# A change to a kernel

A Trainium2 kernel in raw Bass. Each change is traced through the code before it is run; then its result is given, and at the end why.

## The inputs

From the reference program:

~~~python
D_MODEL = 1024
BATCH = 1
SEQ = 256
DEPTH = 2
N_MIXERS = 2
N_SSD = (DEPTH + 1) // 2
N_FOX = DEPTH // 2
EPS = 1e-6
SSD_EXPAND = 2
SSD_D_INNER = SSD_EXPAND * D_MODEL
SSD_HEAD_DIM = 64
SSD_HEADS = SSD_D_INNER // SSD_HEAD_DIM
SSD_GROUPS = 4
SSD_HPG = SSD_HEADS // SSD_GROUPS
SSD_STATE = 128
SSD_CONV = 4
SSD_CHUNK = 128
SSD_CONV_DIM = SSD_D_INNER + 2 * SSD_GROUPS * SSD_STATE
SSD_IN_DIM = SSD_D_INNER + SSD_CONV_DIM + SSD_HEADS
FOX_HEAD_DIM = 64
FOX_HEADS = D_MODEL // FOX_HEAD_DIM
FOX_D = FOX_HEADS * FOX_HEAD_DIM
FOX_IN_DIM = 4 * FOX_D + FOX_HEADS
Q_BLOCK = 128
D_FF = 2816
FFN_CONV = 3
DEPTH_2 = 1
N_META = 16
BLOCK = 128
MLA_HEADS = 8
QK_NOPE = 64
QK_ROPE = 32
V_HEAD = 64
Q_LORA = 256
KV_LORA = 128
ROPE_THETA = 10000.0
MLA_WIDTH = MLA_HEADS * V_HEAD
CONV_CH = 512
CONV_K = 31
CONV_WIDTH = CONV_CH
MIX_WIDTH = MLA_WIDTH + CONV_WIDTH
IN_COLS = 2 * CONV_CH + Q_LORA + KV_LORA + QK_ROPE
N_KEYS = 128
N_EXPERTS = N_KEYS * N_KEYS
PEER_HEADS = 8
def setup_inputs(seed=0):
    out = dict(first_inputs(seed))
    for name, value in second_inputs(seed + 1).items():
        if name != "x":
            out[name + "_2"] = value
    return out
def setup_inputs(seed=0):
    import zlib
    import numpy as np
    out = dict(_drawn_inputs(seed))
    spreads = {}
    factors = {'mix_norm_g': 3.358,
     'ffn_norm_g': 4.5,
     'ssd_conv_b': 3.243,
     'ssd_norm_g': 4.706,
     'fox_q_norm_g': 8.0,
     'fox_k_norm_g': 8.0,
     'ffn_conv_b': 6.569,
     'g_mix_norm_2': 3.02,
     'g_q_2': 5.916,
     'g_kv_2': 3.88,
     'conv_b_2': 3.1,
     'g_conv_ln_2': 13.636,
     'b_conv_ln_2': 13.439,
     'g_out_attn_2': 16.05,
     'g_out_conv_2': 16.586,
     'g_ffn_norm_2': 32.053,
     'g_final_2': 7.969}
    for name, (base, spread) in spreads.items():
        noise = np.random.default_rng([zlib.crc32(name.encode()), seed]).standard_normal(out[name].shape)
        drawn = base * np.exp(spread * noise) if base else spread * noise
        out[name] = __import__('jax').numpy.asarray(drawn.astype(out[name].dtype))
    for name, factor in factors.items():
        out[name] = (out[name] * factor).astype(out[name].dtype)
    return out
~~~

## The kernel

This version passes the check below. Parts that the changes do not touch are left out, as marked.

~~~python
import math
import numpy as np
import concourse.bass as bass
from concourse import mybir
F32 = mybir.dt.float32
F32R = mybir.dt.float32r
BF16 = mybir.dt.bfloat16
U32 = mybir.dt.uint32
I32 = mybir.dt.int32
ACT = mybir.ActivationFunctionType
ALU = mybir.AluOpType
AX = mybir.AxisListType
P = 128
# ... lines 14 to 21 left out
INNER = 2048
GROUPS = 4
STATE = 128
HEADS = 32
HPG = 8
HD = 64
# ... lines 28 to 95 left out
def build(nc, A, out):
# ... lines 97 to 159 left out
    xdt = sb("xdt", [P, NT, INNER])
    dec = [sb("dec0", [P, HPG, P]), sb("dec1", [P, HPG, P], at=xn_at + 8192)]
    xdst = sb("xdst", [P, HPG, HD], at=xn_at + 12288)
# ... lines 163 to 172 left out
    dtv = sb("dtv", [P, 12, NT, HEADS], at=xn_at)
# ... lines 174 to 181 left out
    DA = HD + 2
# ... lines 183 to 203 left out
    mv = sb("mv", [P, 3, MH, HD])
# ... lines 205 to 261 left out
    ps = nc.alloc_psum_tensor("ps", [P, 8, 512], F32)
# ... lines 263 to 280 left out
    def bc(ap, axis, shape):
        return ap.unsqueeze(axis).broadcast_to(shape)
# ... lines 283 to 288 left out
    def sig_a(ins, s):
        signal("a", ins, s)
    def sig_v(ins, s):
        signal("v", ins, s)
# ... lines 293 to 348 left out
    def act_split(act, q, k, g, src, xh_):
        for c in (2 * q, 2 * q + 1):
            ins = nc.scalar.activation(xh_[:, c, :], src(c), ACT.Copy, scale=cols[:, g + c:g + c + 1] if isinstance(g, int) else g[:, c:c + 1])
# ... lines 352 to 358 left out
    def act_norm(act, k, g, pending, xh_=None):
# ... lines 360 to 370 left out
        for q in range(4):
            nc.scalar.activation(h[:, 2 * q:2 * q + 2, :].rearrange("p a b -> p (a b)"), ps[:, 4 + q, :], ACT.Copy).then_inc(h_kept, 1)
# ... lines 373 to 432 left out
    def chain_mark(v, s):
        sig_v(v.memset(stat[:, 127:128], 0.0), s)
    def pe_out(pe, src, nv, u0, done0):
        def fill(n):
            pe.wait_ge(y_ready, 1 if n == 0 else max(3, n // 2 + 1))
# ... lines 438 to 451 left out
    def out_split(v, n, gain, u0, done0, bank=2):
# ... lines 453 to 456 left out
        if gain is None:
            chain_v(v.tensor_copy(oh[:, n % 2], src))
            sig_v(v.tensor_tensor(ol[:, n % 2], src, oh[:, n % 2].bitcast(F32), ALU.subtract), o_ready)
        else:
# ... lines 461 to 466 left out
            sig_v(ins, o_ready)
# ... lines 468 to 472 left out
    def split_hi(act, u, slot, rnd):
        act.wait_ge(raw_in[slot], 16 * rnd)
        act.wait_ge(unit_used, u - 2)
        nc.scalar.activation(hi[slot][:], raw[slot][:], ACT.Copy).then_inc(hi_done, 1)
# ... lines 477 to 484 left out
    cb_mm, xdt_made, row_mm, dec_ready, m_ready, y_mm, yoff_mm = (
        sem(n) for n in ("cb_mm", "xdt_made", "row_mm", "dec_ready", "m_ready", "y_mm", "yoff_mm"))
    xdst_ready, st_mm, st_ready, z_evac, y_added, gated, g_ssq, y_ready = (
        sem(n) for n in ("xdst_ready", "st_mm", "st_ready", "z_evac", "y_added", "gated", "g_ssq", "y_ready"))
# ... lines 489 to 648 left out
    def _(pe):
# ... lines 650 to 657 left out
        def cumsum():
            pe.wait_ge(da_ready, 1)
            for c in range(NT):
                pe.matmul(ps[:, 5, c * HEADS:(c + 1) * HEADS], tri[:], dtv[:, 1, c, :], start=True, stop=True)
            pe.matmul(ps[:, 5, 2 * HEADS:3 * HEADS], ones[:], dtv[:, 1, 0, :], start=True, stop=True)
            for c in range(NT):
                for part in range(3):
                    m = pe.matmul(ps[part * HEADS:(part + 1) * HEADS, 5, (c + 1) * P:(c + 2) * P], dtv[:, 1, c, :], tri[:],
                                  start=True, stop=True)
            m.then_inc(acs_mm, 1)
        def xs_turn(v):
            pe.wait_ge(xbc_silu, 4 + v + 1)
            pe.wait_ge(xs_evac, max(v, 1))
            if v >= 2:
                pe.wait_ge(xdt_made, v - 1)
# ... lines 673 to 690 left out
                    pe_squares(pe, 0, True, True)
                m = three(pe, ps[:, 0, SEQ:2 * SEQ], wh[:, k, P:2 * P], wl[:, k, P:2 * P], xc[:, k, :], xcl[:, k, :],
                          k == 0, k == KC - 1)
            m.then_inc(unit_used, 1)
        def ssd():
            pe.wait_ge(consts, 1)
            for u in range(12):
                if u == 0:
                    first_unit()
                else:
                    unit_wait(pe, u)
                    if u >= 2:
                        pe.wait_ge(xbc_conv, u - 1)
                    pe_a(pe, u % RING, [ps[:, u % 2, 0:SEQ], ps[:, u % 2, SEQ:2 * SEQ]])
                if u == 1:
                    dt_rows()
                if u == 5:
                    cumsum()
                if u == 3:
                    pe.wait_ge(xbc_silu, 2)
                    for g in range(GROUPS):
                        m = pe.transpose(ps[:, 2, g * P:(g + 1) * P], bct[:, g, 0:P], ident[:])
                    m.then_inc(bt_filled, 1)
                if u >= 5:
                    xs_turn(u - 5)
            def z_unit(n):
                unit_wait(pe, U_Z + n)
                if n < 2:
                    pe.wait_ge(xbc_conv, 11 + n)
                else:
                    pe.wait_ge(z_evac, n - 1)
                pe_b(pe, (U_Z + n) % RING, [(ps[:, n % 2, t * 256:(t + 1) * 256], t * P, P) for t in range(NT)])
            def rowbc(i):
                g, c = CORE[i]
                pe.wait_ge(acs_ready, 1)
                if i >= 1:
                    pe.wait_ge(dec_ready, i)
                for q in range(2):
                    pe.matmul(ps[:, 4 + q, :], negm[:, T2 - P:], bc(identb[:], 1, [P, 4, P]), start=True, stop=False)
                    for r in range(4 * q, 4 * q + 4):
                        hd = g * HPG + r
                        m = pe.matmul(ps[:, 4 + q, (r % 4) * P:(r % 4 + 1) * P], head_at[0:3 * HEADS, hd:hd + 1].broadcast_to([3 * HEADS, P]),
                                      sum_rows[0:3 * HEADS, c * P:(c + 1) * P], start=False, stop=r % 4 == 3)
                m.then_inc(row_mm, 1)
            def y_diag(i):
                pe.wait_ge(m_ready, i + 1)
                if i >= 1:
                    pe.wait_ge(y_added, i)
                g, c = CORE[i]
                for r in range(HPG):
                    hd = g * HPG + r
                    m = pe.matmul(ps[:, 6, r * HD:(r + 1) * HD], dec[i % 2][:, r, :], xdt[:, c, hd * HD:(hd + 1) * HD], start=True, stop=True)
                m.then_inc(y_mm, 1)
                if c == 1:
                    pe.wait_ge(st_ready, g + 1)
                    pe.matmul(ps[:, 7, :], bct[:, GROUPS + g, P:2 * P], st_t[:], start=True, stop=True).then_inc(yoff_mm, 1)
            def cb(g):
                for c in range(NT):
                    m = pe.matmul(ps[:, 2, c * P:(c + 1) * P], bct[:, g, c * P:(c + 1) * P],
                                  bct[:, GROUPS + g, c * P:(c + 1) * P], start=True, stop=True)
                m.then_inc(cb_mm, 1)
            z_unit(0)
            xs_turn(7)
            for i, (g, c) in enumerate(CORE):
                rowbc(i)
                if i >= 1:
                    y_diag(i - 1)
                if i == 0:
                    pe.wait_ge(xs_evac, 8)
                    pe.wait_ge(xdt_made, 7)
                if c == 0:
                    cb(g)
                if i < 7:
                    z_unit(i + 1)
                if i == 0:
                    pe.wait_ge(xs_evac, 9)
                    pe.wait_ge(xdt_made, 8)
                if c == 0:
                    pe.wait_ge(xdst_ready, g + 1)
                    if g >= 1:
                        pe.wait_ge(st_ready, g)
                    pe.matmul(ps[:, 3, :], b_tm[:, g, :], xdst[:].rearrange("p a b -> p (a b)"),
                              start=True, stop=True).then_inc(st_mm, 1)
            y_diag(7)
            pe_out(pe, y_tm, 8, U_SOUT, 0)
        def ffn(l, u0):
            b = l * FT
            k = 1 + 2 * l
            def up(j, u, par, slot):
                pe.wait_ge(hi_done, u + 1)
                pe.wait_ge(lo_done, u + 1)
                if not isinstance(j, int) or j >= 2:
                    pe.wait_ge(f_read, j + (b - 1))
                first = isinstance(j, int) and j == 0
                pe_a(pe, slot, [ps[:, par, 0:SEQ], ps[:, par, SEQ:2 * SEQ]], ready=4 * k if first else None,
                     middle=(lambda: pe_squares(pe, k, True, False)) if first else None)
            def down(n, half, u, slot, first_k, last_k):
                pe.wait_ge(hi_done, u + 1)
                pe.wait_ge(lo_done, u + 1)
                pe.wait_ge(f_hid, n * 2 + (b + 2))
                pair = slice(2 * half, 2 * half + 2)
                if first_k:
                    pe.wait_ge(h_kept, 4 * k)
                pe_w(pe, slot, hdh[:, pair], hdl[:, pair], first_k, last_k)
            def turn(i, half, first_k):
                up(i * 2, i * 3 + (u0 - 1), 0, (u0 + 2) % RING)
                up(i * 2 + 1, i * 3 + u0, 1, u0 % RING)
                down(i - 1, 1 - half, i * 3 + (u0 + 1), (u0 + 1) % RING, first_k, False)
            up(0, u0, 0, u0 % RING)
            up(1, u0 + 1, 1, (u0 + 1) % RING)
            turn(1, 1, True)
            turn(2, 0, False)
            with nc.tensor.Fori(1, FT // 4) as q:
                turn(q * 2 + 1, 1, False)
                turn(q * 2 + 2, 0, False)
            down(FT // 2 - 1, 0, u0 + FFN_UNITS - 1, (u0 + FFN_UNITS - 1) % RING, False, True)
        def fox():
            H = FH
            def turn(n):
                if n >= 2:
                    pe.wait_ge(t_evac, n - 1)
                b = (5, 0)[n % 2]
                for t in range(NT):
                    pe.transpose(ps[0:DA, b, t * P:(t + 1) * P], fq[:, t, n, :], ident[:])
                for t in range(NT):
                    m = pe.transpose(ps[0:DA, b, (2 + t) * P:(3 + t) * P], fk[:, t, n, :], ident[:])
                m.then_inc(t_filled, 1)
            def scores(n):
                pe.wait_ge(t_evac, n + 1)
                if n >= 2:
                    pe.wait_ge(s_exp, n - 1)
                b = 2 + n % 2
                qt = qkt[n % 2][:].rearrange("p a b -> p (a b)")
                k0, n0, n1 = SEQ, P, 2 * P
                pe.matmul(ps[:, b, 0:n0], qt[0:DA, 0:P], qt[0:DA, k0:k0 + n0], start=True, stop=False)
                pe.matmul(ps[:, b, 0:n0], identb[:], negm[:, T2 - n0:], start=False, stop=True)
                pe.matmul(ps[:, b, n0:n0 + n1], qt[0:DA, P:2 * P], qt[0:DA, k0:k0 + n1], start=True, stop=False)
                pe.matmul(ps[:, b, n0:n0 + n1], identb[:], negm[:, T2 - n1:], start=False, stop=True).then_inc(s_mm, 1)
            def turn_p(n):
                pe.wait_ge(s_exp, n + 1)
                if n >= 1:
                    pe.wait_ge(pt_evac, n)
                for i in range(3):
                    m = pe.transpose(ps[:, 4, i * P:(i + 1) * P], pr[n % 2][:, i, :], ident[:])
                m.then_inc(pt_filled, 1)
            def values(n):
                pe.wait_ge(pt_evac, n + 1)
                b = 6 + (n // 4) % 2
                if n % 4 == 0 and n >= 8:
                    pe.wait_ge(o_evac, n // 4 - 1)
                r = n % 4
                o = [ps[:, b, (t * 4 + r) * HD:(t * 4 + r + 1) * HD] for t in range(NT)]
                pt = prt[n % 2]
                val = lambda t: fv[:, t, n * HD:(n + 1) * HD]
                pe.matmul(o[0], pt[:, 0, :], val(0), start=True, stop=True)
                pe.matmul(o[1], pt[:, 1, :], val(0), start=True, stop=False)
# ... lines 847 to 912 left out
        def mla():
# ... lines 914 to 1021 left out
            def values(n):
                pe.wait_ge(mpt_evac, n + 1)
                r = n % 4
                o = [ps[:, 6 + n // 4, (t * 4 + r) * HD:(t * 4 + r + 1) * HD] for t in range(NT)]
# ... lines 1026 to 1077 left out
        def routing():
# ... lines 1079 to 1087 left out
            for n in range(NT * PH // 2):
# ... lines 1089 to 1091 left out
                for r in range(2):
                    hd = 2 * q + r
                    m = pe.matmul(ps[:, 2 + n % 2, r * 256:(r + 1) * 256], qp[:, hd, t * P:(t + 1) * P], keys[:, hd, :],
# ... lines 1095 to 1187 left out
    def _(act):
# ... lines 1189 to 1193 left out
        act.wait_ge(pool_c, 3)
        s.activation(dtv[:, 8, 0, 0:1], ones[:, 0:1], ACT.Copy)
        act.wait_ge(gain_loaded, 16)
        for q in range(4):
            act.wait_ge(x_loaded[q], 16)
            act_split(act, q, 0, COLS["mix0"], lambda c: h[:, c, :], xc[:])
        for u in range(RING):
            act.wait_ge(raw_in[u], 16)
            s.activation(hi[u][:], raw[u][:], ACT.Copy).then_inc(hi_done, 1)
            if u < 2:
                for q in (2 * u, 2 * u + 1):
                    act_square(act, q, 0, h[:, 2 * q:2 * q + 2, :].rearrange("p a b -> p (a b)"))
        def softplus_neg(e, l, src, ready, n, e_sem, l_sem):
            act.wait_ge(ready, n)
            sig_a(s.activation(e, src, ACT.Exp, scale=-1.0), e_sem)
            act.wait_ge(e_sem, 1)
            sig_a(s.activation(l, e, ACT.Ln, bias=1.0), l_sem)
        def ssd():
            def xs_out(v):
                act.wait_ge(xs_filled, v + 1)
                sig_a(s.activation(x_tm[:, :, v * 256:(v + 1) * 256],
                             ps[:, 2 + v % 2, :].rearrange("p (a b) -> p a b", a=2), ACT.Copy), xs_evac)
            for u in range(12):
                if u == 3:
                    softplus_neg(dtv[:, 2], dtv[:, 3], dtv[:, 4], dt_abs, 1, dt_e, dt_ln)
                    act.wait_ge(rows_loaded, 16)
                    sig_a(s.activation(dtv[:, 5, 0, :], rows[:, ROWS["alog"]:ROWS["alog"] + HEADS], ACT.Exp), da_exp)
                if u == 7:
                    act.wait_ge(acs_ready, 1)
                    s.activation(dtv[:, 8, 0, :], dtv[:, 7, 0, :], ACT.Exp)
                    sig_a(s.activation(dtv[:, 9], dtv[:, 6], ACT.Exp), acs_e)
                act.wait_ge(xbc_conv, u + 1)
                if u < 4:
                    dst = bct[:, 2 * u:2 * u + 2, :]
                else:
                    v = u - 4
                    if v >= 2:
                        act.wait_ge(xs_filled, v - 1)
                    dst = xsf[v % 2][:]
                sig_a(s.activation(dst, cv[u % 2][:], ACT.Silu), xbc_silu)
                act_after(act, u)
                if u == 4:
                    act.wait_ge(bt_filled, 1)
                    sig_a(s.activation(b_tm[:].rearrange("p a b -> p (a b)"), ps[:, 2, :], ACT.Copy), xs_evac)
                if u >= 5:
                    xs_out(u - 5)
            xs_out(7)
            def z_out(n):
                g = n // 2
                act.wait_ge(unit_used, U_Z + n + 1)
                if n % 2 == 1 and g >= 1:
                    act.wait_ge(gated, 2 * g)
                if n % 2 == 0 and g >= 2:
                    act.wait_ge(gated, 2 * g - 2)
                src = ps[:, n % 2, :].rearrange("p (a b) -> p a b", a=2)
                if n == 0:
                    act.wait_ge(rc_ready, 1)
                for t in range(NT):
                    dst = sz[t][:, 256:512] if n % 2 else first_half(g, t)
                    ins = s.activation(dst, src[:, t, :], ACT.Silu, scale=rc[:, t:t + 1])
                sig_a(ins, z_evac)
                act_after(act, U_Z + n)
            def squares(i):
                g, c = CORE[i]
                act.wait_ge(gated, i + 1)
                sig_a(s.activation(xdst_sq[:], y_tm[:, c, g * 512:(g + 1) * 512], ACT.Square,
                             accum_out=stat[:, 16 + i:17 + i]), g_ssq)
            def exps(i):
                g, c = CORE[i]
                act.wait_ge(row_mm, i + 1)
                if i >= 2:
                    act.wait_ge(y_mm, i - 1)
                for r in range(HPG):
                    hd = g * HPG + r
# ... lines 1268 to 1276 stand in the diff
                sig_a(s.activation(st_t[:], ps[:, 3, :], ACT.Copy), st_ready)
                if g >= 1:
                    squares(2 * g - 2)
                    squares(2 * g - 1)
                exps(2 * g + 1)
                z_out(2 * g + 1)
                if g < GROUPS - 1:
                    z_out(2 * g + 2)
            squares(6)
            squares(7)
            for n in range(7):
                act.wait_ge(unit_used, U_SOUT + n + 1)
                act_after(act, U_SOUT + n)
        xdst_sq = cbm_sq
        def ffn(l, u0):
            act_norm(act, 1 + 2 * l, COLS[f"ffn{l}"], (U_SOUT + 7, U_FOUT + 3)[l])
            b = l * FT
            def silu(j):
                act.wait_ge(f_conv, j + (b + 1))
                s.activation(fcv[:], fcv[:], ACT.Silu).then_inc(f_silu, 1)
            def after(u, slot, rnd):
                act.wait_ge(raw_in[slot], rnd * 16)
                act.wait_ge(unit_used, u - (RING - 1))
                s.activation(hi[slot][:], raw[slot][:], ACT.Copy).then_inc(hi_done, 1)
            silu(0)
            act_after(act, u0)
            silu(1)
            act_after(act, u0 + 1)
            with nc.scalar.Fori(1, FT // 2) as i:
                silu(i * 2)
                n = u0 + 2
                after(i * 3 + n, n % RING, i + (n // RING + 1))
                silu(i * 2 + 1)
                n = u0 + 3
                after(i * 3 + n, n % RING, i + (n // RING + 1))
                n = u0 + 4
                after(i * 3 + n, n % RING, i + (n // RING + 1))
        def fox():
            act.wait_ge(r_add, 5)
            act.dma_start(wf[:], A["w_f"]).then_inc(wf_loaded, 16)
            act_norm(act, 2, COLS["mix1"], U_FFN0 + FFN_UNITS - 1)
            act.dma_start(hm[:], A["meta_t"]).then_inc(meta_loaded, 16)
            def turned(n):
                act.wait_ge(t_filled, n + 1)
                if n >= 2:
                    act.wait_ge(s_mm, n - 1)
                b = (5, 0)[n % 2]
                s.activation(qkt[n % 2][0:DA, 0:2].rearrange("p a b -> p (a b)"), ps[0:DA, b, 0:SEQ], ACT.Copy, scale=gqk[0:DA, 0:1])
                sig_a(s.activation(qkt[n % 2][0:DA, 2:4].rearrange("p a b -> p (a b)"), ps[0:DA, b, SEQ:2 * SEQ], ACT.Copy), t_evac)
            def exps(n):
                act.wait_ge(s_max, n + 1)
                b = 2 + n % 2
                pm, n0, n1 = pr[n % 2][:].rearrange("p a b -> p (a b)"), P, 2 * P
                if n >= 2:
                    act.wait_ge(pt_filled, n - 1)
                st = stat[:, 32:32 + 96]
                mx, sm = st[:, 2 * (n % 4):2 * (n % 4) + 2], st[:, 16 + 2 * n:16 + 2 * n + 2]
                s.activation(pm[:, 0:n0], ps[:, b, 0:n0], ACT.Exp, bias=mx[:, 0:1], accum_out=sm[:, 0:1])
                sig_a(s.activation(pm[:, n0:n0 + n1], ps[:, b, n0:n0 + n1], ACT.Exp, bias=mx[:, 1:2],
                             accum_out=sm[:, 1:2]), s_exp)
            for n in range(16):
                if n == 15:
                    turned(0)
                    turned(1)
                act.wait_ge(unit_used, U_FQ + n + 1)
                if n == 0:
                    act.wait_ge(rc_ready, 2)
                src = ps[:, n % 2, :].rearrange("p (a b) -> p a b", a=2)
                part = n % 4
                sl = slice(part * 256, (part + 1) * 256)
                if 4 <= n < 12:
                    q = n - 4
                    if q >= 2:
                        act.wait_ge(b_sq, q - 1)
                    for t in range(NT):
                        ins = s.activation(ps[:, 2 + q % 2, t * 256:(t + 1) * 256], src[:, t, :], ACT.Square, scale=rc[:, t:t + 1])
                    sig_a(ins, q_squares)
                else:
                    dst, fn = (fg, ACT.Sigmoid) if n < 4 else (fv, ACT.Copy)
                    for t in range(NT):
                        ins = s.activation(dst[:, t, sl], src[:, t, :], fn, scale=rc[:, t:t + 1])
                    sig_a(ins, b_evac)
# ... lines 1359 to 1361 left out
            for n in range(FH):
# ... lines 1363 to 1365 left out
                for k in range(2 * n, min(2 * n + 2, CONV_K)):
                    c = COLS["cconv"] + k
                    ins = s.activation(diag[:, k, :], ident[:], ACT.Copy, scale=cols[:, c:c + 1])
# ... lines 1369 to 1372 left out
        def mla():
# ... lines 1374 to 1382 left out
            s.activation(xh[:, :, 0:META], xmh[:], ACT.Copy)
            s.activation(xl[:, :, 0:META], xml[:], ACT.Copy)
            act_after(act, U_FFN1 + FFN_UNITS - 1)
            for q in range(4):
                s.activation(h[:, 2 * q:2 * q + 2, :].rearrange("p a b -> p (a b)"), ps[:, 4 + q, :], ACT.Copy).then_inc(h_kept, 1)
# ... lines 1388 to 1391 left out
            s.activation(dgm[0:META, :], ident[0:META, 0:META], ACT.Copy, scale=rc[0:META, 2:3])
            for q, r in enumerate((0, 1, 3, 4)):
                ins = s.activation(tmp[0][:, q * P:(q + 1) * P], ident[:], ACT.Copy, scale=rc[:, r:r + 1])
            sig_a(ins, row_diag)
            act.wait_ge(unit_used, U_CQ + 1)
            act_after(act, U_CQ)
            for t in range(NT):
                sig_a(s.activation(tmp[3][:, 0:256], ps[:, 0, t * 256:(t + 1) * 256], ACT.Square, scale=rc[:, t:t + 1],
# ... lines 1400 to 1403 left out
            for i in range(3):
                m_ = META if i == 0 else P
                r = rc[0:META, 2:3] if i == 0 else rc[:, i - 1:i]
                sig_a(s.activation(tmp[3][0:m_, 256:256 + P], ps[0:m_, 1, i * 160:i * 160 + P], ACT.Square, scale=r,
                             accum_out=mst[0:m_, (44, 42, 43)[i]:(45, 43, 44)[i]]), lat_ssq)
                act.wait_ge(lat_ssq, 3 + i)
            def conv_gate(n):
# ... lines 1411 to 1413 left out
                sig_a(s.activation(tmp[3][:, 0:T2], ps[:, 5 + 2 * (n % 2), 0:T2], ACT.Sigmoid), c_sig)
# ... lines 1415 to 1417 left out
            for t in range(NT):
                act.wait_ge(uq_mm, t + 1)
                for n in range(2):
                    ins = s.activation(mq[:, t, 4 * n:4 * n + 4, :], ps[:, t * 2 + n, 0:384].rearrange("p (a b) -> p a b", a=4),
                                       ACT.Copy, scale=1.0 / math.sqrt(QD))
                sig_a(ins, uq_evac)
            conv_gate(3)
            for i in range(3):
                m_ = META if i == 0 else P
                if i == 2:
                    act.wait_ge(mkt_filled, 1)
                    sig_a(s.activation(mkt[0:QD].rearrange("p a b -> p (a b)"), ps[0:QD, 0, 0:MH * META], ACT.Copy), mkt_evac)
                act.wait_ge(ukv_mm, i + 1)
                b0 = 4 + 2 * (i % 2)
                for n in range(2):
                    src = ps[0:m_, b0 + n, :].rearrange("p (a b) -> p a b", a=4)
                    s.activation(mk[0:m_, i, 4 * n:4 * n + 4, 0:NOPE], src[:, :, 0:NOPE], ACT.Copy)
                    s.activation(mv[0:m_, i, 4 * n:4 * n + 4, :], src[:, :, NOPE:128], ACT.Copy)
                sig_a(s.activation(mk[0:m_, i, :, NOPE:QD], bc(kr[0:m_, i, :], 1, [m_, MH, ROPE]), ACT.Copy), ukv_evac)
            h0 = FH
            def turned(n):
# ... lines 1439 to 1441 left out
                sig_a(s.activation(mqt[n % 2][0:QD].rearrange("p a b -> p (a b)"), ps[0:QD, 0, :], ACT.Copy), t_evac)
            def exps(n):
# ... lines 1444 to 1449 left out
                sig_a(s.activation(pm[:, n0:n0 + n1], ps[:, b, n0:n0 + n1], ACT.Exp, bias=mx[:, 1:2],
                             accum_out=sm[:, 1:2]), s_exp)
            def p_turned(n):
# ... lines 1453 to 1455 left out
                s.activation(mpt[n % 2][:, 0:3, :].rearrange("p a b -> p (a b)"), ps[:, 4, 0:384], ACT.Copy)
                sig_a(s.activation(mpt[n % 2][0:META, 3:5, :].rearrange("p a b -> p (a b)"), ps[0:META, 5, 0:256], ACT.Copy), mpt_evac)
# ... lines 1458 to 1464 left out
            def squares(half, done):
# ... lines 1466 to 1468 left out
                sig_a(s.activation(stat[:, 8:9], mst[:, 48:49], ACT.Copy), done)
            def highs(n):
# ... lines 1471 to 1473 left out
                for kk in range(2):
                    g = COLS["gout"] + 2 * n + kk
                    ins = s.activation(oh[:, n % 2, kk], ps[:, 2 + n % 2, kk * SEQ:(kk + 1) * SEQ], ACT.Copy, scale=cols[:, g:g + 1])
# ... lines 1477 to 1483 left out
            for t in range(NT):
                act.wait_ge(ln_ready, t + 1)
                sig_a(s.activation(mix[:, t, 512:1024], ps[:, t, :], ACT.Silu), ln_silu)
# ... lines 1487 to 1494 left out
        def expert_split(m, s, f, rnd, used):
# ... lines 1496 to 1499 left out
            nc.scalar.activation(hi[s][:, q], raw[s][:, q], ACT.Copy).then_inc(e_hi_done, 1)
        def routing():
# ... lines 1502 to 1505 left out
            for n in range(4):
                act.wait_ge(unit_used, U_WQ + n + 1)
                sig_a(s.activation(qp[:, 2 * n:2 * n + 2, :].rearrange("p a b -> p (a b)"), ps[:, n % 2, :], ACT.Copy), wq_evac)
                act_after(act, U_WQ + n)
                if n == 1:
                    for q in range(4):
                        act.wait_ge(x_scaled, q + 1)
                        for c in (2 * q, 2 * q + 1):
                            ins = s.activation(xc[:, c, :], new_h(c), ACT.Copy)
# ... lines 1515 to 1519 left out
            for n in range(NT * PH // 2):
                t, q = n // 4, n % 4
                act.wait_ge(sc_mm, n + 1)
                sig_a(s.activation(sc[:, t, 4 * q:4 * q + 4, :].rearrange("p a b -> p (a b)"), ps[:, 2 + n % 2, :], ACT.Copy,
                                   scale=rc[:, t:t + 1]), sc_evac)
            for q in range(4):
                act.wait_ge(ht_filled, q + 1)
                sig_a(s.activation(xn[:, q // 2, (q % 2) * 512:(q % 2 + 1) * 512], ps[:, 4 + q, :], ACT.Copy), ht_evac)
            act.dma_start(h_save, xn[:].rearrange("p a b -> p (a b)")).then_inc(h_saved, 16)
        def experts():
# ... lines 1530 to 1535 left out
            def take_gates(n, b):
                act.wait_ge(g_mm, n + 1)
                nc.scalar.activation(gates[:, :, bass.ds(n * GT, GT)],
                                     ps[:, 4 + b, :].rearrange("p (t j) -> p j t", t=GT), ACT.Copy).then_inc(g_evac, 1)
# ... lines 1540 to 1559 left out
            sig_a(s.activation(tv[:], tv[:], ACT.Exp), tv_exp)
# ... lines 1561 to 1578 left out
            sig_a(s.activation(stat[:, 8:9], stat[:, 0:1], ACT.Copy), fin_act)
            act.wait_ge(fin_dve, 1)
            s.activation(fo[:, 0, :], fo[:, 0, :], ACT.Copy, scale=stat[:, 4:5]).then_inc(fin_act, 1)
# ... lines 1582 to 1589 left out
    def _(v):
# ... lines 1591 to 1601 left out
        def ssd():
# ... lines 1603 to 1610 left out
            sig_v(v.tensor_tensor(wdtl[:], wdt[:], wdth[:].bitcast(F32), ALU.subtract), dt_split)
# ... lines 1612 to 1614 left out
            def dt_first():
                v.wait_ge(dt_mm, 1)
                v.wait_ge(rows_loaded, 16)
                for t in range(NT):
                    ins = v.scalar_tensor_tensor(dtv[:, 10, t, :], ps[:, 4, t * HEADS:(t + 1) * HEADS], rc[:, t:t + 1], RH("dtb", HEADS), ALU.mult, ALU.add)
                ch(ins)
                ch(v.tensor_scalar(dtv[:, 11], dtv[:, 10], -1.0, None, ALU.mult))
                sig_v(v.tensor_tensor(dtv[:, 4], dtv[:, 10], dtv[:, 11], ALU.max), dt_abs)
            def dt_finish():
                v.wait_ge(dt_ln, 1)
                log1p_parts(dtv[:, 2], dtv[:, 3], dtv[:, 4], dtv[:, 11])
                ch(v.scalar_tensor_tensor(dtv[:, 0], dtv[:, 10], 0.0, dtv[:, 3], ALU.max, ALU.add))
                v.wait_ge(da_exp, 1)
                ch(v.scalar_tensor_tensor(dtv[:, 1], dtv[:, 0], -1.0, bc(dtv[:, 5, 0, :], 1, [P, NT, HEADS]), ALU.mult, ALU.mult))
                chain_mark(v, da_ready)
            def acs():
                v.wait_ge(acs_mm, 1)
                ch(v.tensor_copy(dtv[:, 6], ps[:, 5, 0:64].rearrange("p (a b) -> p a b", a=2)))
                ch(v.tensor_tensor(dtv[:, 7, 0, :], ps[:, 5, 64:96], dtv[:, 6, 0, :], ALU.subtract))
                ch(v.tensor_scalar(dtv[:, 10], dtv[:, 6], -1.0, None, ALU.mult))
# ... lines 1635 to 1642 left out
                ch(v.tensor_copy(sum_rows[second], sum_rest[second]))
                ch(v.tensor_copy(sum_rows[third], sum_rest[third]))
                ch(v.tensor_tensor(sum_rest[third], sum_rest[third], sum_rows[third], ALU.subtract))
                ch(v.tensor_copy(sum_rows[third], sum_rest[third]))
                chain_mark(v, acs_ready)
            def make_xdt(n):
                v.wait_ge(xs_evac, n + 2)
                sig_v(v.tensor_tensor(xdt[:, :, n * 256:(n + 1) * 256].rearrange("p t (a b) -> p t a b", a=4),
                                      ps[:, 2 + n % 2, :].rearrange("p (t a b) -> p t a b", t=2, a=4),
                                      dtv[:, 0, :, 4 * n:4 * n + 4].unsqueeze(3).broadcast_to([P, NT, 4, HD]), ALU.mult), xdt_made)
            w0 = COLS["sconv"]
            for u in range(12):
                if u == 0:
                    v.wait_ge(cols_loaded, 16)
                if u == 2:
                    dt_first()
                if u == 4:
                    dt_finish()
                if u == 6:
                    acs()
                v.wait_ge(unit_used, u + 1)
                both = ps[:, u % 2, :].rearrange("p (a b) -> p a b", a=2)
                ch(v.tensor_tensor(both, both, bc(rrow[:, META:], 1, [P, 2, SEQ]), ALU.mult))
                if u >= 2:
                    v.wait_ge(xbc_silu, u - 1)
                tiles = [16 + 2 * u, 17 + 2 * u] if u < 4 else [2 * (u - 4), 2 * (u - 4) + 1]
                for f, tile in enumerate(tiles):
                    src, dst = ps[:, u % 2, f * SEQ:(f + 1) * SEQ], cv[u % 2][:, f, :]
                    w = lambda n: cols[:, w0 + 5 * tile + n:w0 + 5 * tile + n + 1]
                    ch(v.tensor_scalar(dst, src, w(3), w(4), ALU.mult, ALU.add))
                    for s_ in (1, 2, 3):
                        ins = v.scalar_tensor_tensor(dst[:, s_:SEQ], src[:, 0:SEQ - s_], w(3 - s_), dst[:, s_:SEQ], ALU.mult, ALU.add)
                        if s_ < 3 or f == 0:
                            ch(ins)
                sig_v(ins, xbc_conv)
                if u >= 6:
                    make_xdt(u - 6)
            v.wait_ge(acs_e, 1)
            make_xdt(6)
            make_xdt(7)
            def scale_group(g, bank):
                v.wait_ge(g_ssq, 2 * g + 2)
                r = stat[:, 24 + 2 * g:26 + 2 * g]
                rsqrt(v, ch, r, stat[:, 16 + 2 * g:18 + 2 * g], 512, rs[:, 0, 0:2], ps[:, bank, 0:2], rs[:, 2, 0:2])
                for c in range(NT):
                    yg = y_tm[:, c, g * 512:(g + 1) * 512]
                    ins = v.tensor_scalar(yg, yg, r[:, c:c + 1], None, ALU.mult)
                sig_v(ins, y_ready)
            hsl = lambda g: slice(g * HPG, (g + 1) * HPG)
            def add_y(i):
                g, c = CORE[i]
                yg = y_tm[:, c, g * 512:(g + 1) * 512]
                v.wait_ge(y_mm, i + 1)
                ch(v.tensor_tensor(yg, yg, ps[:, 6, :], ALU.add))
                if c == 1:
                    v.wait_ge(yoff_mm, g + 1)
                    ch(v.tensor_tensor(tmp[1][:].rearrange("p (a b) -> p a b", a=HPG), ps[:, 7, :].rearrange("p (a b) -> p a b", a=HPG),
                                       bc(dtv[:, 9, 1, hsl(g)], 2, [P, HPG, HD]), ALU.mult))
                    ch(v.tensor_tensor(yg, yg, tmp[1][:], ALU.add))
                chain_mark(v, y_added)
            def gate_group(g):
                v.wait_ge(z_evac, 2 * g + 2)
                for c in range(NT):
                    yg = y_tm[:, c, g * 512:(g + 1) * 512]
                    if g % 2 == 0:
                        sig_v(v.tensor_tensor(yg, yg, sz[c][:], ALU.mult), gated)
                    else:
                        ch(v.tensor_tensor(yg[:, 0:256], yg[:, 0:256], first_half(g, c), ALU.mult))
                        sig_v(v.tensor_tensor(yg[:, 256:512], yg[:, 256:512], sz[c][:, 256:512], ALU.mult), gated)
            def gate_and_scale(n):
                if n == 2:
                    add_y(2 * GROUPS - 1)
                    gate_group(GROUPS - 1)
                if n == 3:
# ... lines 1717 to 1727 stand in the diff
                    add_y(i - 1)
                v.wait_ge(dec_ready, i + 1)
                v.wait_ge(cb_mm, g + 1)
                sig_v(v.tensor_tensor(dec[i % 2][:], dec[i % 2][:], bc(ps[:, 2, c * P:(c + 1) * P], 1, [P, HPG, P]), ALU.mult), m_ready)
                if g >= 1 and c == 0:
                    gate_group(g - 1)
                if g >= 1 and c == 1:
                    v.wait_ge(st_ready, g + 1)
                    scale_group(g - 1, 3)
            dve_out(v, 8, COLS["snorm"], U_SOUT, 0, gate_and_scale)
        def ffn(l, u0):
            k_ = 1 + 2 * l
            dve_norm(v, k_, COLS[f"ffn{l}"], (U_SOUT + 8, U_FOUT + 4)[l])
            dve_acc(v, k_)
            dve_rows(v, k_)
            b = l * FT
            w0 = COLS[f"fconv{l}"]
            def tile(j, par, half, used):
                src, val = ps[:, par, 0:SEQ], ps[:, par, SEQ:2 * SEQ]
                hid = ps[:, 2 + par, 0:SEQ]
                w = lambda n: cols[:, bass.ds(j * 4 + (w0 + n), 1)]
                k = (j + b) * 4
                at = 2 * half + par
                both = ps[:, par, :].rearrange("p (a b) -> p a b", a=2)
                v.wait_ge(unit_used, used)
                v.tensor_tensor(both, both, bc(rrow[:, META:], 1, [P, 2, SEQ]), ALU.mult).then_inc(f_chain, 1)
                v.wait_ge(f_chain, k + 1)
                v.tensor_scalar(fcv[:], src, w(2), w(3), ALU.mult, ALU.add).then_inc(f_chain, 1)
                v.wait_ge(f_chain, k + 2)
                v.scalar_tensor_tensor(fcv[:, 1:SEQ], src[:, 0:SEQ - 1], w(1), fcv[:, 1:SEQ], ALU.mult, ALU.add).then_inc(f_chain, 1)
                v.wait_ge(f_chain, k + 3)
                v.scalar_tensor_tensor(fcv[:, 2:SEQ], src[:, 0:SEQ - 2], w(0), fcv[:, 2:SEQ], ALU.mult, ALU.add).then_inc(f_conv, 1)
                v.wait_ge(f_silu, j + (b + 1))
                v.tensor_tensor(hid, fcv[:], val, ALU.mult).then_inc(f_read, 1)
                v.wait_ge(f_read, j + (b + 1))
                v.tensor_copy(hdh[:, at, :], hid).then_inc(f_chain, 1)
                v.wait_ge(f_chain, k + 4)
                v.tensor_tensor(hdl[:, at, :], hid, hdh[:, at, :].bitcast(F32), ALU.subtract).then_inc(f_hid, 1)
            tile(0, 0, 0, u0 + 1)
            tile(1, 1, 0, u0 + 2)
            with nc.vector.Fori(0, FT // 4) as q:
                for half in (1, 0):
                    n = 2 - half
                    tile(q * 4 + 2 * n, 0, half, q * 6 + (u0 + 3 * n))
                    tile(q * 4 + 2 * n + 1, 1, half, q * 6 + (u0 + 3 * n + 1))
        def meta_split():
            g1, g2 = COLS["final"], COLS["mix2"]
            ch(v.tensor_tensor(gmix[:], cols[:, g1:g1 + KC], cols[:, g2:g2 + KC], ALU.mult))
            ch(v.memset(w2[:, :, 0], 1.0))
            ch(v.tensor_tensor(w2[:, :, 1], cols[:, g1:g1 + KC], cols[:, g1:g1 + KC], ALU.mult))
            v.wait_ge(meta_loaded, 16)
            ch(v.tensor_tensor(hmt[:], hm[:], hm[:], ALU.mult))
            ch(v.tensor_reduce(hms[:], hmt[:].rearrange("p a b -> p b a"), AX.X, ALU.add))
            ch(v.tensor_tensor(hmt[:], hm[:], bc(cols[:, g2:g2 + KC], 2, [P, KC, META]), ALU.mult))
            ch(v.tensor_copy(xmh[:], hmt[:]))
            ch(v.tensor_tensor(xml[:], hmt[:], xmh[:].bitcast(F32), ALU.subtract))
        def fox():
            H = FH
            st = stat[:, 32:128]
            dve_norm(v, 2, COLS["mix1"], U_FFN0 + FFN_UNITS)
            dve_acc(v, 2)
            v.wait_ge(wf_loaded, 16)
            ch(v.tensor_copy(wfh[:], wf[:]))
            sig_v(v.tensor_tensor(wfl[:], wf[:], wfh[:].bitcast(F32), ALU.subtract), wf_split)
            dve_cols(v, 2)
            gc = COLS["fqk"]
            ch(v.memset(gqk[:], 1.0))
            ch(v.scalar_tensor_tensor(gqk[0:HD], cols[0:HD, gc:gc + 1], HD ** -0.5, cols[0:HD, gc + 1:gc + 2], ALU.mult, ALU.mult))
            ch(v.memset(fq[:, :, :, HD], 1.0))
            ch(v.memset(fk[:, :, :, HD + 1], 1.0))
            pair = lambda c: ps[:, 6, c:c + 2 * FH].rearrange("p (a b) -> p a b", a=2)
            v.wait_ge(h_kept, 8)
            v.wait_ge(f_mm, 1)
            for t in range(NT):
# ... lines 1802 to 1804 left out
            sig_v(v.scalar_tensor_tensor(fst[:, 5], pair(32), -1.0, fst[:, 0], ALU.mult, ALU.max), f_abs)
# ... lines 1806 to 1817 left out
            for q in range(8):
# ... lines 1819 to 1822 left out
                sig_v(v.tensor_reduce(eight(0), ps[:, 2 + q % 2, :].rearrange("p (t a b) -> p t a b", t=2, a=4), AX.X, ALU.add), b_sq)
                ch(v.tensor_scalar(rs[:, 0, 0:8], ps[:, 4, 0:8], 1.0 / HD, EPS, ALU.mult, ALU.add))
                rsqrt(v, ch, ps[:, 4, 32:40], None, HD, rs[:, 0, 0:8], ps[:, 4, 16:24], rs[:, 1, 0:8])
                ch(v.tensor_tensor(r8, eight(32), bc(rc[:, 0:NT], 2, [P, NT, 4]), ALU.mult))
                sig_v(v.tensor_tensor(dst[:, :, 4 * part:4 * part + 4, 0:HD], ps[:, q % 2, :].rearrange("p (t a b) -> p t a b", t=2, a=4),
                                      r8.unsqueeze(3).broadcast_to([P, NT, 4, HD]), ALU.mult), qk_norm)
                if q == 3:
                    v.wait_ge(cum_mm, 1)
                    cum = ps[:, 5, 0:2 * FH].rearrange("p (a b) -> p a b", a=2)
                    ch(v.tensor_copy(fq[:, :, :, HD + 1], cum))
                    ch(v.tensor_scalar(fk[:, :, :, HD], cum, -1.0, None, ALU.mult))
            def maxes(n):
# ... lines 1835 to 1840 left out
                sig_v(v.tensor_reduce(mx[:, 1:2], ps[:, b, n0:n0 + n1], AX.X, ALU.max, negate=True), s_max)
            def turned(n):
# ... lines 1843 to 1845 left out
                sig_v(v.tensor_copy(prt[n % 2][:].rearrange("p a b -> p (a b)"), ps[:, 4, 0:384]), pt_evac)
            def outs(q):
# ... lines 1848 to 1851 left out
                for t in range(NT):
                    o = xn[:, t, q * 256:(q + 1) * 256]
                    ins = v.tensor_tensor(o.rearrange("p (a b) -> p a b", a=4), ps[:, b, t * 256:(t + 1) * 256].rearrange("p (a b) -> p a b", a=4),
                                          sm.rearrange("p (a b) -> p b a", b=2)[:, t, :].unsqueeze(2).broadcast_to([P, 4, HD]), ALU.mult)
                sig_v(ins, o_evac)
# ... lines 1857 to 1859 left out
                sig_v(ins, o_gated)
# ... lines 1861 to 1874 left out
        def mla():
# ... lines 1876 to 1922 left out
            def conv_gate(n):
# ... lines 1924 to 1926 left out
                sig_v(v.tensor_tensor(two, two, bc(rrow[:], 1, [P, 2, T2]), ALU.mult), c_scaled)
                v.wait_ge(c_sig, n + 1)
                sig_v(v.tensor_tensor(hc[:, n, HCW - T2:], tmp[3][:, 0:T2], ps[:, b, 0:T2], ALU.mult), c_read)
            conv_gate(0)
            conv_gate(1)
            def rotate(x1, x2, scale, cosv, sinv, t1, t3, o1, o2):
                ch(v.scalar_tensor_tensor(t1, x2, scale, sinv, ALU.mult, ALU.mult))
                ch(v.scalar_tensor_tensor(t3, x1, scale, sinv, ALU.mult, ALU.mult))
                ch(v.scalar_tensor_tensor(x1, x1, scale, cosv, ALU.mult, ALU.mult))
                ch(v.scalar_tensor_tensor(x2, x2, scale, cosv, ALU.mult, ALU.mult))
# ... lines 1937 to 1948 left out
            ch(v.tensor_tensor(cqt[:], ps[:, 2, :].rearrange("p (a b) -> p a b", a=2), bc(cols[:, g0:g0 + 2], 2, [P, 2, SEQ]), ALU.mult))
# ... lines 1950 to 1957 left out
            for t in range(NT):
# ... lines 1959 to 1962 left out
                cosv, sinv = (bc(ps[:, 0, 384 + (2 + 2 * t + q) * 16:384 + (3 + 2 * t + q) * 16], 1, [P, MH, 16]) for q in range(2))
# ... lines 1964 to 1973 left out
            def maxes(n):
# ... lines 1975 to 1980 left out
                sig_v(v.tensor_reduce(mx[:, 1:2], ps[:, b, n0:n0 + n1], AX.X, ALU.max, negate=True), s_max)
            def outs(q):
# ... lines 1983 to 1985 left out
                for t in range(NT):
                    o = mix[:, t, q * 256:(q + 1) * 256]
                    ins = v.tensor_tensor(o.rearrange("p (a b) -> p a b", a=4), ps[:, 6 + q, t * 256:(t + 1) * 256].rearrange("p (a b) -> p a b", a=4),
                                          sm.rearrange("p (a b) -> p b a", b=2)[:, t, :].unsqueeze(2).broadcast_to([P, 4, HD]), ALU.mult)
# ... lines 1990 to 2011 left out
            sig_v(ins, mix_a)
# ... lines 2013 to 2016 left out
            def lows(n):
# ... lines 2018 to 2022 left out
                sig_v(ins, o_ready)
# ... lines 2024 to 2035 left out
            for t in range(NT):
                m = ps[:, t, :]
                ch(v.scalar_tensor_tensor(m, m, ag[:, t, 0:1], RH("lng", 512), ALU.subtract, ALU.mult))
                sig_v(v.scalar_tensor_tensor(m, m, r[:, t:t + 1], RH("lnb", 512), ALU.mult, ALU.add), ln_ready)
# ... lines 2040 to 2046 left out
            sig_v(ins, mix_c)
            lows(2)
            lows(3)
        def routing():
# ... lines 2051 to 2100 left out
            sig_v(v.tensor_tensor(tvf, tvf, bc(stat[:, 16:32], 2, [P, NT * PH, TOPK]), ALU.subtract), tv_sub)
# ... lines 2102 to 2108 left out
            ch(v.tensor_tensor(tvf, tvf, bc(stat[:, 16:32], 2, [P, NT * PH, TOPK]), ALU.mult))
# ... lines 2110 to 2187 left out
def kernel(**inputs):
# ... lines 2189 to 2217 left out
    cols = np.concatenate(
        [chunks(a["mix_norm_g"][0]), chunks(a["ffn_norm_g"][0]), chunks(a["mix_norm_g"][1]), chunks(a["ffn_norm_g"][1]),
# ... lines 2220 to 2224 left out
         chunks(a["final_norm_g"]), np.concatenate([qk_gain, np.zeros((P - HD, 2), qk_gain.dtype)], axis=0)], axis=1)
# ... lines 2226 to 2249 left out
~~~

## The check

Each version is built for the chip and then run in the instruction-level simulator with its race detector on. The run must end, and the outputs must be finite and agree with the reference within bounds. A version can fail by a data race, a semaphore race, a deadlock, NaN or inf, wrong values, a read of memory that it has not written, or a refusal by the build. The simulator fills memory that was never written with NaN and refuses most reads of bytes that still belong to an earlier tile.

## Change 1, to the kernel above

~~~diff
--- before.py
+++ after.py
@@ -1268,9 +1268,21 @@
                     ins = s.activation(dec[i % 2][:, r, :], ps[:, 4 + r // 4, (r % 4) * P:(r % 4 + 1) * P], ACT.Exp,
                                        bias=dtv[:, 10, c, hd:hd + 1])
                 sig_a(ins, dec_ready)
+            def state_input(g):
+                act.wait_ge(xdt_made, 2 * g + 2)
+                if g >= 1:
+                    act.wait_ge(st_mm, g)
+                for r in range(HPG):
+                    hd = g * HPG + r
+                    ins = s.activation(xdst[:, r, :], xdt[:, 0, hd * HD:(hd + 1) * HD], ACT.Copy, scale=dtv[:, 8, 0, hd:hd + 1])
+                sig_a(ins, xdst_ready)
             z_out(0)
             for g in range(GROUPS):
+                if g == 0:
+                    state_input(0)
                 exps(2 * g)
+                if g >= 1:
+                    state_input(g)
                 act.wait_ge(st_mm, g + 1)
                 if g >= 1:
                     act.wait_ge(yoff_mm, g)
@@ -1717,11 +1729,6 @@
                     scale_group(GROUPS - 1, 0)
             for i, (g, c) in enumerate(CORE):
                 xg = x_tm[:, c, g * 512:(g + 1) * 512].rearrange("p (a b) -> p a b", a=HPG)
-                if c == 0:
-                    if g >= 1:
-                        v.wait_ge(st_mm, g)
-                    sig_v(v.tensor_tensor(xdst[:], xdt[:, c, g * 512:(g + 1) * 512].rearrange("p (a b) -> p a b", a=HPG),
-                                          bc(dtv[:, 8, 0, hsl(g)], 2, [P, HPG, HD]), ALU.mult), xdst_ready)
                 yv = y_tm[:, c, g * 512:(g + 1) * 512].rearrange("p (a b) -> p a b", a=HPG)
                 ch(v.tensor_tensor(yv, xg, bc(RH("dskip", HEADS)[:, hsl(g)], 2, [P, HPG, HD]), ALU.mult))
                 if i >= 1:
~~~

### Trace

1. The diff, in order.
 - ACT hunk, first part: adds `state_input(g)`. It waits `xdt_made` and `st_mm`, reads `xdt[:, 0, ...]` and `dtv[:, 8, 0, hd:hd+1]`, writes `xdst`, and increments `xdst_ready` once per group.
 - ACT hunk, second part: calls it before `exps(0)` for g = 0, and after `exps(2 * g)` for g = 1..3.
 - DVE hunk: removes the `st_mm` wait and the `tensor_tensor` that wrote `xdst` and incremented `xdst_ready`. The producer of `xdst_ready` moves from DVE to ACT.

2. Arithmetic and operands. The old form multiplied `xdt[:, 0, g*512:(g+1)*512]`, viewed as 8 × 64, by `dtv[:, 8, 0, hsl(g)]` broadcast over 64. The new one takes hd = 8g + r, so its columns are hd*64..(hd+1)*64. For g = 3, r = 7, hd = 31 and the columns are 1984..2048, which is in bounds. The scale is a `[P, 1]` SBUF operand, and ACTIVATE accepts pointer scales. Source and destination keep their tensors and dtypes. Values match.

3. Is `xdt` written before ACT reads it? `make_xdt(n)` writes columns n*256..(n+1)*256 and signals `xdt_made` once. Group g needs n = 2g and 2g+1, hence count 2g+2. Group 0 waits for 2, group 3 for 8. Closed by `act.wait_ge(xdt_made, 2 * g + 2)`.

4. `dtv[:, 8, 0, :]` is written by ACT itself at u = 7, and now ACT reads it. The old DVE reader had `v.wait_ge(acs_e, 1)`; the printed lines show no such wait on ACT. Is there another path? ACT's `xbc_silu` signal of u = 7 (count 8) comes after the Exp in a strict FIFO. DVE at u = 9 executes `v.wait_ge(xbc_silu, 8)` and then signals `xbc_conv` to 10, and ACT at u = 9 waits `xbc_conv, 10`. That is a real semaphore round trip begun after the write, and it precedes `state_input(0)`. It holds provided a later ACT increment covers an earlier ACT write, which is what the old `acs_e` signal (attached to the `dtv[:, 9]` write) also needed.

5. WAR on `xdst`: the PE state matmul of group g-1 reads it and increments `st_mm` to g. ACT waits `st_mm, g` before rewriting. Group 0 has no earlier matmul reader. `xdst` sits at `xn_at + 12288`, after `dec1` (8192 plus 8*128*4 = 4096 ends at 12288), and `dtv` takes 12*2*32*4 = 3072 bytes from `xn_at`. No overlap among these; other users of that address are in lines left out.

6. Could it deadlock?
 - g = 0: ACT needs `xdt_made` 2, which DVE gives long before its core loop. PE does `rowbc(0)`, `cb(0)`, `z_unit(1)` (needs `xbc_conv` 12), then `xdst_ready` 1. ACT supplies it before `exps(0)`.
 - g = 1: `exps(2)` needs `row_mm` 3 and `y_mm` 1. PE issues `rowbc(2)` after `dec_ready` 2. `state_input(1)` then needs `xdt_made` 4 and `st_mm` 1. PE meanwhile runs `y_diag(1)`, `cb(1)` and `z_unit(3)` (`z_evac` 2, from `z_out(0)` and `z_out(1)`), then meets `xdst_ready` 2.
 - g = 3: `exps(6)` needs `row_mm` 7 and `y_mm` 5; `state_input(3)` needs `xdt_made` 8 and `st_mm` 3, all earlier. PE then passes `xdst_ready` 4 and `st_ready` 3.
 No cycle appears.

7. What else did the removed DVE signal order? DVE's old increment of `xdst_ready` to g+1 stood at the head of DVE iteration i = 2g, behind everything DVE did in iteration 2g-1. The tail of that iteration, for g-1 >= 1, is `v.wait_ge(st_ready, g'+1)` and `scale_group(g' - 1, 3)` with g' = g-1. `scale_group` passes `ps[:, bank, 0:2]` with bank = 3 to `rsqrt` as an operand. PE's state matmul writes all of `ps[:, 3, :]`. So PE's `wait_ge(xdst_ready, g + 1)` kept that matmul after DVE's use of bank 3. Does some other wait do so now?

8. Middle trip, g = 2. DVE iteration i = 3 (g' = 1, c = 1) runs `add_y(2)`, which makes `y_added` 3, then signals `m_ready` 4, then waits `st_ready` 2 and runs `scale_group(0, 3)` on bank 3. PE's iteration i = 4 before the state matmul has these waits:
 - `rowbc(4)`: `acs_ready` 1, from DVE's `acs()` long before, and `dec_ready` 4, from ACT `exps(3)`.
 - `y_diag(3)`: `m_ready` 4 and `y_added` 3, both signalled before `scale_group(0, 3)`; then `st_ready` 2, from ACT.
 - `cb(2)`: none.
 - `z_unit(5)`: `z_evac` 4 from ACT, plus `unit_wait`, whose body is left out but is named for weight units.
 - `xdst_ready` 3, now from ACT; `st_ready` 2, from ACT.
 None follows `scale_group(0, 3)`.

9. Could ACT carry the order indirectly? Before `state_input(2)`, ACT has waited `gated` up to 2: `squares(0)`, `squares(1)`, `z_out(3)` (2*1 = 2) and `z_out(4)` (2*2-2 = 2). Those come from `gate_group(0)` in DVE iteration 2. `exps(4)` waits `row_mm` 5 and `y_mm` 3; `y_mm` 3 comes from `y_diag(2)`, needing `m_ready` 3. `state_input(2)` waits `xdt_made` 6 and `st_mm` 2. All are satisfiable before `scale_group(0, 3)` runs. The signal ending `scale_group` is `y_ready`, waited for by PE only in `pe_out`, after the core loop.

10. So DVE's operations on `ps[:, 3, 0:2]` at i = 3 and the PE write of `ps[:, 3, :]` for g = 2 are unordered. They share actual bytes, columns 0 and 1, as well as the bank. ACT's copy of bank 3 into `st_t` for g = 2, ordered only by `st_mm` 3, is likewise unordered with DVE. The Trainium skill's PSUM page says two engines in one bank and quadrant must be separated by a semaphore, since the hardware raises a collision instead of stalling. The same pair returns at g = 3: `scale_group(1, 3)` at i = 5 against the matmul at i = 6.

11. Other dependencies of the removed block. Bank 2: `cb(g)` overwrites what DVE's `m_ready` product read at i = 2g-1; `y_diag(2g-1)` waits that `m_ready`, so it stays ordered. Bank 3 at g = 0: `make_xdt(7)` reads it, and PE waits `xdt_made, 8` explicitly. `scale_group(3, 0)` runs on bank 0 after the core loop and never leaned on `xdst_ready`.

12. Weighing. Values, bounds and liveness hold on the printed lines. The fault is the lost DVE-to-PE edge over PSUM bank 3, first met between `scale_group(0, 3)` and the state matmul of g = 2. The body of `rsqrt` is left out, yet bank 3 is handed to it in the scratch position, and the preceding `st_ready` wait guards that very bank. The race detector is expected to report a data race on PSUM.

Verdict before the run: it fails with a data race (chance of passing: 6 in 100).

### Result

The version failed with a data race.

~~~text
PsumBankConflict: PSUM bank conflict (core 0): PE WRITE(ps) and the earlier DVE READ(ps) both use PSUM bank 3, partitions 0-31, and nothing orders them: the earlier instruction is DVE instruction #209 and engine PE is only synchronized with DVE instructions through #198.
Prior Instruction I-9845 : DVE TensorScalarPtr wait:S[dve_chain]>=160 out=[dt.float32@stat_51_set+24:[[128, 128], [1, 2]]] in=[dt.float32@rs_58_set+64:[[96, 128], [1, 2]], 1.5, dt.float32@ps_set+1536:[[4096, 128], [1, 2]]] op0=AluOpType.add reverse0=False op1=AluOpType.mult reverse1=False apply_transpose=False is_tensor_scalar_addr=False is_scalar_tensor_tensor=True is_tensor_tensor_scan=False negate_second_output=False  update:S[dve_chain]++1
Current Instruction I-1905 :  PE Matmult wait:S[st_ready]>=2 out=[dt.float32@ps_set+1536:[[4096, 128], [1, 512]]] in=[dt.float32@xdst_93_set:[[512, 128], [1, 512]], dt.float32@b_tm_88_set+256:[[512, 128], [1, 128]]] start_tensor_calc=True stop_tensor_calc=True tile_size=(128, 128) tile_position=(0, 0)  update:S[st_mm]++1
~~~

## Trying a fix

Steps 7 to 10 found this fault. PE's `Matmult` waiting `st_ready` 2 is the state matmul of g = 2; DVE #209 is the bank 3 scratch read in `scale_group(0, 3)`, while PE is ordered only through #198. PE needs `y_ready`: 1 for g = 2, 2 for g = 3.

~~~diff
--- before.py
+++ after.py
@@ -770,4 +770,6 @@
                     if g >= 1:
                         pe.wait_ge(st_ready, g)
+                    if g >= 2:
+                        pe.wait_ge(y_ready, g - 1)
                     pe.matmul(ps[:, 3, :], b_tm[:, g, :], xdst[:].rearrange("p a b -> p (a b)"),
                               start=True, stop=True).then_inc(st_mm, 1)
~~~

Each `scale_group` raises `y_ready` once, after its bank 3 scratch work, so both later state matmuls follow it. The new risk is a deadlock. `scale_group(0, 3)` needs `g_ssq` 2 and `st_ready` 2, and `scale_group(1, 3)` needs `g_ssq` 4 and `st_ready` 3; neither needs the matmul that waits for it. The waits in `pe_out` keep their counts. Another ordering lost in left-out lines remains a small risk, so a pass is likely. Chance of passing: 90 in 100.

The patched version passed the check.

The pass confirms that `y_ready` gives PE the missing order behind `scale_group` at g = 2 and g = 3; the patched version was not run on a chip. The patch cures the fault and keeps ACT as producer. It also holds the matmul behind the `y_tm` scaling, since `y_ready` is raised only after it. The same wait in `state_input` would hold ACT as well. The forecast's "its bank 3 scratch work" is false for `scale_group(GROUPS - 1, 0)`, which uses bank 0.

## Why change 1 failed

The Trainium skill's PSUM page gives the deciding rule: accesses by two engines to one bank and quadrant need a semaphore between them. Before the change, DVE raised `xdst_ready` behind its own `scale_group`, so PE's one wait guarded bank 3 as well. The page says the chip raises a collision error and the reader mostly gets wrong data when the two overlap. Columns 0 and 1 could also be overwritten before the read. A chip run is exposed to both (not run).

The trace in hindsight. Steps 7 to 10 decided it: they named the lost DVE-to-PE edge and the exact pair.

Step 10 is false in "ordered only by `st_mm` 3": ACT's copy into `st_t` at g = 2 also waits `act.wait_ge(yoff_mm, g)`, value 2. That comes from `y_diag(3)`, which also does not follow `scale_group(0, 3)`, so the finding stands.

Steps 7 and 12 rested on the left-out body of `rsqrt`, and step 8 on that of `unit_wait`. The message settles both: the bank 3 read exists, and no PE wait reaches it. The repeat at g = 3 (`scale_group(1, 3)`) is covered in the patched version by `y_ready` 2.

To carry over. When the producer of a semaphore moves to another engine, list what the old engine did before its increment, PSUM scratch included. Where a waiter's later work conflicts with any of it, by bytes or by PSUM bank and quadrant, check that some other chain of waits still orders the two.
